# A change to a kernel

A Trainium2 kernel in Tile. Each change is traced through the code before it is run; then its result is given, and at the end why.

## The inputs

From the reference program:

~~~python
D_MODEL = 1024
BATCH = 1
SEQ = 256
DEPTH = 2
D_MIX = D_MODEL
HEAD_DIM = 64
A_HEADS = 4
A_WIDTH = A_HEADS * HEAD_DIM
A_CHUNK = 128
B_HEADS = 8
B_DK = 64
B_DV = 64
B_WIDTH = B_HEADS * B_DV
B_CONV = 4
B_CHUNK = 64
C_HEADS = 4
C_DK = 32
C_DV = 64
C_KEY = C_HEADS * C_DK
C_WIDTH = C_HEADS * C_DV
C_RANK = 16
C_TAU = 16.0
C_CHUNK = 64
D_FF = 2816
ALPHA = (2.0 * DEPTH) ** 0.25
BETA_INIT = (8.0 * DEPTH) ** -0.25
EPS = 1e-5
SPLITS = (A_WIDTH, A_WIDTH,
          3 * B_WIDTH, B_WIDTH, B_HEADS, B_HEADS,
          C_KEY, C_KEY, C_WIDTH, C_WIDTH, C_RANK)
D_IN = sum(SPLITS)
DEPTH_2 = 1
MIX_WIDTH = D_MODEL
A_WIDTH_2 = MIX_WIDTH // 2
B_WIDTH_2 = MIX_WIDTH - A_WIDTH_2
A_HEADS_2 = A_WIDTH_2 // HEAD_DIM
B_HEADS_2 = B_WIDTH_2 // (2 * HEAD_DIM)
DIL_PATTERNS = ((128, 1), (512, 4), (2048, 16))
BAND_BLOCK = 128
Q_BLOCK = 128
N_EXPERTS = 32
TOP_K = 4
D_FF_2 = D_MODEL
SWIGLU_LIMIT = 7.0
SWIGLU_ALPHA = 1.702
MOE_BLOCK = 128
RMS_EPS = 1e-6
def setup_inputs(seed=0):
    out = dict(first_inputs(seed))
    for name, value in second_inputs(seed + 1).items():
        if name != "x":
            out[name + "_2"] = value
    return out
def setup_inputs(seed=0):
    import zlib
    import numpy as np
    out = dict(_drawn_inputs(seed))
    spreads = {}
    factors = {'sgu_ln_g': 5.6,
     'sgu_ln_b': 8.0,
     'gla_gate_up': 2.705,
     'gla_gate_b': 5.015,
     'gla_norm_g': 2.787,
     'norm1_g_2': 3.433,
     'a_q_norm_g_2': 8.0,
     'a_k_norm_g_2': 8.0,
     'b_q_norm_g_2': 6.852,
     'b_k_norm_g_2': 6.672,
     'lambda_q1_2': 62.232,
     'lambda_k1_2': 200.0,
     'lambda_q2_2': 3.185,
     'diff_norm_g_2': 4.298,
     'b_router_2': 17.279,
     'b_gate_up_2': 38.856,
     'b_down_2': 48.944,
     'norm2_g_2': 2.814}
    for name, (base, spread) in spreads.items():
        noise = np.random.default_rng([zlib.crc32(name.encode()), seed]).standard_normal(out[name].shape)
        drawn = base * np.exp(spread * noise) if base else spread * noise
        out[name] = jnp.asarray(drawn.astype(out[name].dtype))
    for name, factor in factors.items():
        out[name] = (out[name] * factor).astype(out[name].dtype)
    return out
~~~

## The kernel

This version passes the check below. Parts that the changes do not touch are left out, as marked.

~~~python
import itertools
import math
from contextlib import ExitStack
import concourse.bass as bass
import concourse.tile as tile
from concourse import mybir
from concourse._compat import with_exitstack
F32 = mybir.dt.float32
F32R = mybir.dt.float32r
AF = mybir.ActivationFunctionType
OP = mybir.AluOpType
AX = mybir.AxisListType
PSUM = bass.MemoryType.PSUM
P = 128
D = 1024
KD = D // P
T = 256
# ... lines 18 to 21 left out
def drain(steps):
    for _ in steps:
        pass
def v8(x):
    return x.rearrange("p (h i) -> p h i", h=8)
class Kernel:
    def __init__(self, ctx, tc, a, out):
# ... lines 29 to 39 left out
        for name in ("wh", "wl"):
            setattr(self, name, pool(name, 4, reuse_waits="tile"))
# ... lines 42 to 44 left out
    def n(self, s):
        self.uid += 1
        return f"{s}_{self.uid}"
    def bank(self, tag="m"):
# ... lines 49 to 51 left out
    def consts(self):
        nc, c = self.nc, self.const
        with self.tc.tile_pool(name="cscratch", bufs=1) as tmp:
            self.make_consts(tmp)
        self.xn = [self.keep.tile([P, D], F32, name=f"xn{t}") for t in range(2)]
        self.xT = self.xp.tile([P, KD, 2 * T], F32R, tag="xT", name="xT")
    def make_consts(self, tmp):
# ... lines 59 to 61 left out
        self.ident = c.tile([P, P], F32, name="ident")
        nc.vector.tensor_scalar(self.ident, io, 0.0, None, op0=OP.is_equal)
# ... lines 64 to 66 left out
    def mix_consts(self, tmp, io):
        nc, c = self.nc, self.modp
        def iota(shape, pattern, base=0, mult=0, name=None):
# ... lines 70 to 76 left out
        self.same = c.tile([P, P], F32, name="same")
        nc.vector.tensor_scalar(self.same, f64, p64, None, op0=OP.is_equal)
        self.incl = c.tile([P, P], F32, name="incl")
        nc.vector.scalar_tensor_tensor(self.incl, io, 0.0, self.same, op0=OP.is_ge, op1=OP.mult)
        self.after = c.tile([P, P], F32, name="after")
        nc.vector.scalar_tensor_tensor(self.after, io, 0.0, self.same, op0=OP.is_lt, op1=OP.mult)
# ... lines 83 to 96 left out
        self.ms = c.tile([P, 64], F32, name="ms")
        nc.vector.tensor_scalar(self.ms, fi, pm, None, op0=OP.is_gt)
        f16 = iota([P, 8], [[16, 8]], name="f16")
        lo = tmp.tile([P, 8], F32, name="lo16")
        nc.vector.tensor_scalar(lo, f16, pc, None, op0=OP.is_le)
# ... lines 102 to 154 left out
    def row_into(self, r, src, queue=None):
        (queue or self.nc.gpsimd).dma_start(r, bass.AP(tensor=src.tensor, offset=src.offset, ap=[[0, P], [1, src.shape[-1]]]))
    def rows(self, pool, src, width, name, queue=None):
# ... lines 158 to 179 left out
    def to_T(self, src, t, ks=range(KD), psum=None, halves=None):
        nc = self.nc
        ks = list(ks)
        for at in range(0, len(ks), 4):
# ... lines 184 to 211 left out
    def up_pieces(self, w1, w3, c, small=False):
        src = [w[:, c * 256 : (c + 1) * 256].rearrange("(k p) f -> p k f", p=P) for w in (w1, w3)]
# ... lines 214 to 217 left out
    def up_ahead(self, w1, w3, small=False, low=None):
        halves = self.up_pieces(w1, w3, 0, small)
        return halves, (self.split(x, low) for x in halves[0])
    def ffn(self, w1, w3, w2, ln_g, ln_b, defer=2, extra=2, ahead=None, then=None, hook={}, after=None):
# ... lines 222 to 225 left out
        with self.tc.tile_pool(name=self.n("ffn"), bufs=2, reuse_waits="tile") as pool:
            acc = [[self.bank() for _ in range(2)] for _ in range(2)]
            def up(c):
                halves, hl = ahead if c == 0 else (self.up_pieces(w1, w3, c), None)
# ... lines 230 to 258 left out
            def down(c, gT):
                r = self.piece(w2[c * 256 : (c + 1) * 256, :].rearrange("(k p) f -> p k f", p=P))
                late = c >= NCH - defer
                pools = (pool, "dh", 2 * extra), (pool, "dl", 2 * extra)
                for j in range(2):
                    h, l = self.split(r[:, j : j + 1], pools=pools if c >= NCH - extra else None)
                    if late:
                        kept.append((gT, j, h, l))
                    for t in range(1 if late else 2):
                        for q in range(2):
                            products(gT, j, t, q, h, l, c == 0 and j == 0, (c in (0, NCH - 1)) and j == 1)
                        if c == 0 and j == 1:
                            self.residual(acc[t], t, 2.0 * ALPHA)
# ... lines 272 to 302 left out
    def natural_parts(self, srcs, n, q, low=None):
        r = self.raw_half()
        v = r[:, : 4 * n].rearrange("p (k f) -> p k f", k=4)
        at = 0
# ... lines 307 to 360 left out
    def mixing(self, l, ahead, after):
        nc, a, tc = self.nc, self.a, self.tc
        cols = lambda c0, c1: a["w_in"][l][:, c0:c1]
        with tc.tile_pool(name=self.n("mix"), bufs=1, reuse_waits="tile") as mp, tc.tile_pool(name=self.n("md"), bufs=1, space=bass.MemoryType.DRAM) as dp:
# ... lines 365 to 406 left out
            drain(fill)
# ... lines 408 to 415 left out
            def products(ks, t, qs):
                for k in ks:
                    xh, xl = (self.xT[:, k, at + t * P : at + (t + 1) * P] for at in (0, T))
                    for q in qs:
                        h, lo = (x[:, 0, q * 512 : (q + 1) * 512] for x in hl[k - 2])
# ... lines 421 to 446 left out
    def out_gemm(self, acc, w, xT, ks, first, last, scale=None, gain=None):
        nc = self.nc
        for k0 in ks:
# ... lines 450 to 452 left out
            for j in range(2):
                h, lo = self.split(r[:, j : j + 1])
# ... lines 455 to 472 left out
    def gate_out(self, o, gate, heads, dst):
        nc = self.nc
        hv = lambda x: x.rearrange("p (h i) -> p h i", h=heads)
        sq = self.b2("osq")[:, : heads * 64]
# ... lines 477 to 479 left out
        nc.vector.tensor_tensor(sq, o, gate, op=OP.mult)
# ... lines 481 to 574 left out
        S = [None] * 4
# ... lines 576 to 621 left out
    def unit(self, x, bias):
        nc = self.nc
        sq = self.b4("sq").rearrange("p (b i) -> p b i", b=4)
# ... lines 625 to 649 left out
    def ada(self, r, pool):
# ... lines 651 to 655 left out
        src = a["b_ada_2"]
        nc.gpsimd.dma_start(br, bass.AP(tensor=src.tensor, offset=src.offset + r * 2048, ap=[[512, 4], [0, 32], [1, 512]]))
        acc = pool.tile([P, 4, 512], F32, tag="ada", name=self.n("ada"))
# ... lines 659 to 688 left out
    def mod_out(self):
        self.mods = self.ctx.enter_context(self.tc.tile_pool(name="mods", bufs=1, space=bass.MemoryType.DRAM)).tile([3, 4, 512], F32, name="mods")
# ... lines 691 to 693 left out
    def mod_row(self, r, ix):
        src = self.mods[ix // 2, 2 * (ix % 2) : 2 * (ix % 2) + 2].rearrange("a f -> (a f)")
# ... lines 696 to 716 left out
        for at, val in ((2.0, math.log(2.0)), (3.0, math.log(1.5))):
# ... lines 718 to 723 left out
    def mod_norm(self, t, src, A, B, h, sq, halves=None):
        nc = self.nc
        ss = self.sp.tile([P, 1], F32, tag="mn_s", name=self.n("mn_s"), bufs=2)
        nc.scalar.activation(sq, src, AF.Square, accum_out=ss)
        r = self.rstd(self.sp, ss, 1e-6, scale=1.0 / D)
        hs = [slice(q * 512, (q + 1) * 512) for q in range(2)]
        for s in hs:
            nc.vector.tensor_tensor(h[:, s], src[:, s], A[:, s], op=OP.mult)
        for s in hs:
            nc.vector.scalar_tensor_tensor(h[:, s], h[:, s], r, B[:, s], op0=OP.mult, op1=OP.add)
        self.to_T(h, t, halves=halves)
    def attention_loads(self, ap):
        nc, a = self.nc, self.a
        gt = ap.tile([P, P], F32, name="gt")
        nc.gpsimd.memset(gt, 0.0)
        for i, name in enumerate(("a_q_norm_g_2", "a_k_norm_g_2", "b_q_norm_g_2", "b_k_norm_g_2")):
            for c in range(2):
                nc.sync.dma_start(gt[i : i + 1, c * 64 : c * 64 + 64], a[name])
        lq = ap.tile([P, 4, 64], F32, name="lq")
        for i, name in enumerate(("lambda_q1_2", "lambda_k1_2", "lambda_q2_2", "lambda_k2_2")):
            self.row_into(lq[:, i], a[name][0], nc.sync)
        dg = self.rows(ap, a["diff_norm_g_2"][0], 128, "dg", nc.sync)
        self.att_par = gt, lq, dg
    def route_loads(self, pool, scratch):
        nc, a = self.nc, self.a
        wr = scratch.tile([P, KD, 32], F32, name="wr")
        nc.gpsimd.dma_start(wr, a["w_router_2"][0].rearrange("(k p) e -> p k e", p=P))
        br = self.rows(pool, a["b_router_2"][0], 32, "br")
        w = pool.tile([P, KD, 2, 32], F32R, name="wrs")
        nc.scalar.activation(w[:, :, 0], wr, AF.Copy)
        nc.vector.tensor_tensor(w[:, :, 1], wr, w[:, :, 0].bitcast(F32), op=OP.subtract)
        self.route_par = br, w.rearrange("p k s e -> p k (s e)")
    def attention(self, after_norm, scratch, ob, ahead):
        nc, a = self.nc, self.a
        with self.tc.tile_pool(name="att", bufs=1, reuse_waits="tile") as ap:
            gt, lq, dg = self.att_par
            s01, s23, x2 = self.slot(), self.slot(), self.slot([P, KD, 2 * T], F32R)
# ... lines 761 to 778 left out
            nc.tensor.transpose(b[:, :P], gt, self.ident)
# ... lines 780 to 788 left out
            nc.vector.scalar_tensor_tensor(nlam, ls[:, 1:2], -0.2, ls[:, 0:1], op0=OP.add, op1=OP.subtract)
            nc.vector.tensor_scalar(dg, dg, 0.8, None, op0=OP.mult)
            def qk(i, w, col):
                out = qkT[i]
                sq = square(squares[i] if i in squares else scratch())
                nc.scalar.activation(sq, w, AF.Square)
                ss = ap.tile([P, 16], F32, tag="qss", name=self.n("qss"), bufs=2)
                nc.vector.tensor_reduce(ss, sq.rearrange("p t (h i) -> p (t h) i", h=8), AX.X, OP.add)
                r = self.rstd_wide(ap, ss, 1e-6, 1.0 / 64)
                nc.vector.tensor_tensor(sq.rearrange("p t (h i) -> p (t h) i", h=8), w.rearrange("p t (h i) -> p (t h) i", h=8),
                                        r[:, :, None].to_broadcast([P, 16, 64]), op=OP.mult)
                def turn():
                    for t in range(2):
                        b = self.bank()
                        for p in range(4):
                            nc.tensor.transpose(b[:, p * P : (p + 1) * P], sq[:, t, p * P : (p + 1) * P], self.ident)
                        nc.scalar.activation(out[:, :, t * P : (t + 1) * P], b.rearrange("p (a i) -> p a i", a=4), AF.Copy, scale=gcol[:, col : col + 1])
                return out, turn
            def values(i, v):
                w = self.natural([cols(i)], 512)
                for t in range(2):
                    nc.scalar.activation(v[t], w[:, t], AF.Copy)
                return v
            parts = ((0, slice(0, P)), (1, slice(P, 384)))
            def scores(q, k, rows, p, bias):
# ... lines 814 to 817 left out
                probs.append(s)
# ... lines 819 to 827 left out
            def transposed(s):
                b = self.bank()
                for i in range(3):
                    nc.tensor.transpose(b[:, i * P : (i + 1) * P], s[:, i * P : (i + 1) * P], self.ident)
                eT = ap.tile([P, 384], F32, tag="eT", name=self.n("eT"), bufs=3)
                nc.scalar.activation(eT, b[:, :384], AF.Copy)
                return eT
            kept = {}
            def a_scores(p):
                for hd in (2 * p, 2 * p + 1):
                    s, den = scores(qa, ka, slice(hd % 2 * 64, hd % 2 * 64 + 64), p, self.biasA[:, hd])
                    for t, cs in parts:
                        nc.vector.tensor_scalar(s[:, cs], s[:, cs], den[:, t : t + 1], None, op0=OP.mult)
                    kept[hd] = s
            def a_values(p):
                eT = [transposed(kept[2 * p + c]) for c in range(2)]
                o = self.bank()
                for c in range(2):
                    r, hd = slice(c * 64, c * 64 + 64), 2 * p + c
# ... lines 847 to 849 left out
                hi, lo = xk(p)[:, 0:T], xk(p)[:, T:]
                nc.scalar.activation(hi, o[:, :T], AF.Copy)
                nc.vector.tensor_tensor(lo, o[:, :T], hi.bitcast(F32), op=OP.subtract)
            def b_scores(hd):
                s0, d0 = scores(qb, kb, slice(0, 64), hd, self.biasB[:, hd])
                s1, d1 = scores(qb, kb, slice(64, 128), hd, self.biasB[:, hd])
                nc.vector.tensor_scalar(d1, d1, nlam, None, op0=OP.mult)
                for t, cs in parts:
                    nc.vector.tensor_scalar(s0[:, cs], s0[:, cs], d0[:, t : t + 1], None, op0=OP.mult)
                    nc.vector.scalar_tensor_tensor(s0[:, cs], s1[:, cs], d1[:, t : t + 1], s0[:, cs], op0=OP.mult, op1=OP.add)
                kept[hd] = s0
            def b_values(hd):
# ... lines 862 to 867 left out
                oc = slice(hd * P, (hd + 1) * P)
# ... lines 869 to 874 left out
            def b_turn(t):
                b = self.bank()
                for k in range(4):
                    nc.tensor.transpose(b[:, k * P : (k + 1) * P], ob[t][:, k * P : (k + 1) * P], self.ident)
                v = b.rearrange("p (k i) -> p k i", k=4)
                hi = xT2[4][:, :, t * P : (t + 1) * P]
                nc.scalar.activation(hi, v, AF.Copy)
                nc.vector.tensor_tensor(xT2[4][:, :, T + t * P : T + (t + 1) * P], v, hi.bitcast(F32), op=OP.subtract)
            def at(*steps):
                stages.append(lambda: [f(*x) for f, *x in steps])
            qb, turn = qk(3, w3, 2)
            at(), at((turn,))
            w4 = self.natural([cols(4)], 512)
            self.rows2 = after_norm()
            gain2 = self.gain_rows(self.rows2[0], "norm2_g_2", scratch())
            next(gain2)
            kb, turn = qk(4, w4, 3)
            at(), at((turn,))
            next(gain2)
            values(5, vb)
            at((b_scores, 0)), at((b_scores, 1))
            w0 = self.natural([cols(0)], 512)
            qa, turn = qk(0, w0, 0)
            at((b_values, 0), (b_scores, 2)), at((turn,), (b_values, 1))
            w1 = self.natural([cols(1)], 512)
            ka, turn = qk(1, w1, 1)
            at((b_scores, 3), (b_values, 2)), at((turn,))
# ... lines 902 to 908 left out
            acc = [self.wide() for _ in range(2)]
            at((a_scores, 1)), at((a_values, 0)), at((a_scores, 2)), at((a_values, 1), (a_scores, 3))
            at((a_values, 2)), at((a_values, 3))
            drain(self.out_gemm(acc, a["w_out_2"][0], xk, (4, 6, 0), True, False, 1.0, g1))
            r = self.scaled(self.piece(a["w_out_2"][0][2 * P : 4 * P, :].rearrange("(k p) f -> p k f", p=P)), g1)
            hl = [self.split(r[:, j : j + 1]) for j in range(2)]
            for t in range(2):
                for q in range(2):
                    for k in (2, 3):
                        xh, xl = (xk(k)[:, o + t * P : o + (t + 1) * P] for o in (0, T))
                        h, lo = (x[:, 0, q * 512 : (q + 1) * 512] for x in hl[k - 2])
                        for x, w, stop in ((xh, h, False), (xh, lo, False), (xl, h, k == 3)):
                            nc.tensor.matmul(acc[t][:, q], x, w, start=False, stop=stop, skip_group_check=True)
        return acc
    def moe_consts(self):
        nc, c = self.nc, self.const
        self.i64 = c.tile([P, 64], F32, name="i64")
        nc.gpsimd.iota(self.i64, pattern=[[1, 64]], base=0, channel_multiplier=0, allow_small_or_imprecise_dtypes=True)
        self.before = c.tile([P, P], F32, name="before")
        nc.vector.tensor_tensor(self.before, self.causal, self.ident, op=OP.subtract)
        self.ones = c.tile([P, P], F32, name="ones")
        nc.vector.memset(self.ones, 1.0)
        self.eye32 = c.tile([P, 32], F32, name="eye32")
        nc.vector.tensor_reduce(self.eye32, self.ident.rearrange("p (j e) -> p e j", j=4), AX.X, OP.add)
    def route(self, mp, acc, rb):
        nc, a = self.nc, self.a
        E = 32
        br, wr = self.route_par
        x3 = self.raw2.tile([P, KD, 2 * T], F32R, tag="raw2", name=self.n("xT3"))
        halves = [x3[:, 0:4], x3[:, 4:8]]
        self.prefetch(5)
        self.moe_tiles()
        b = self.bank()
# ... lines 942 to 948 stand in the diff
                nc.tensor.matmul(c, wr[:, k], x, start=(k == 0), stop=(k == KD - 1))
            lt = mp.tile([64, 2 * P], F32, name=self.n("lT"))
# ... lines 951 to 956 stand in the diff
        ix = mp.tile([P, 2, 8], mybir.dt.uint32, name="ix")
        for t in range(2):
            nc.vector.tensor_tensor(lg[:, t], w[:, t], br, op=OP.add)
            nc.vector.max(top[:, t], lg[:, t])
            nc.vector.max_index(ix[:, t], top[:, t], lg[:, t])
        ixf = mp.tile([P, 2, 8], F32, name="ixf")
        nc.vector.tensor_copy(ixf, ix)
        one, mask = self.one, self.mask
        wide = lambda x: x.to_broadcast([P, 2, 4, E])
        nc.vector.tensor_tensor(one, wide(self.i64[:, None, None, :E]), wide(ixf[:, :, 0:4, None]), op=OP.is_equal)
        nc.vector.tensor_reduce(mask, one.rearrange("p t j e -> p t e j"), AX.X, OP.add)
        b = self.bank()
        nc.tensor.matmul(b[:, 0:E], self.before, mask[:, 0], start=True, stop=True)
        nc.tensor.matmul(b[:, E : 2 * E], self.before, mask[:, 1], start=True, stop=False)
        nc.tensor.matmul(b[:, E : 2 * E], self.ones, mask[:, 0], start=False, stop=True)
        pv = self.place
        nc.vector.scalar_tensor_tensor(pv, b[:, : 2 * E].rearrange("p (t e) -> p t e", t=2), 1.0, mask, op0=OP.add, op1=OP.mult)
        nc.vector.tensor_scalar(pv, pv, -1.0, None, op0=OP.add)
    def gates(self):
        nc, mo, top, one, mask, E = self.nc, self.sp, self.top, self.one, self.mask, 32
        neg = mo.tile([P, 2], F32, name="neg")
        nc.vector.tensor_scalar(neg, top[:, :, 0], -1.0, None, op0=OP.mult)
        ex, den = mo.tile([P, 2, 4], F32, name="ex"), mo.tile([P, 2], F32, name="den")
# ... lines 980 to 982 left out
        nc.vector.tensor_tensor(ex, ex, den[:, :, None].to_broadcast([P, 2, 4]), op=OP.mult)
        nc.vector.tensor_tensor(one, one, ex[:, :, :, None].to_broadcast([P, 2, 4, E]), op=OP.mult)
        nc.vector.tensor_reduce(self.gate, one.rearrange("p t j e -> p t e j"), AX.X, OP.add)
# ... lines 986 to 988 left out
        cnt = mo.tile([P, E + 1], F32, name="cnt")
        nc.vector.tensor_copy(cnt[:, :E], c)
        nc.vector.tensor_reduce(cnt[:, E:], cnt[:, :E], AX.X, OP.max)
        self.cnt = mo.tile([P, E + 1], mybir.dt.int32, name="cnti")
        nc.vector.tensor_copy(self.cnt, cnt)
    def moe_order(self):
        for e in range(33):
            if e < 32:
                yield from ((self.gu_piece(e, i), (0, 2)) for i in range(4))
            if e:
                yield from ((self.dn_piece(e - 1, q), (0, 2, 3, 4) if e == 32 and q else (0, 4)) for q in range(2))
    def gu_piece(self, e, i):
        x = self.a["w_gate_up_2"][0]
        if isinstance(e, int):
            return x[e][i * 256 : (i + 1) * 256, :].rearrange("(p j) f -> p j f", j=2)
        return x[bass.ds(e, 1), i * 256 : (i + 1) * 256, :].rearrange("o (p j) f -> p (o j) f", j=2)
# ... lines 1005 to 1009 left out
    def slot(self, shape=(P, 4096), dtype=F32):
        return self.slotp.tile(list(shape), dtype, tag="slot", name=self.n("slot"))
    def moe_slots(self):
        self.turn = itertools.count()
        while True:
            for name in ("rawE", "xp", "slotp", "raw", "slotp", "raw", "raw2", "slotp", "raw2"):
                if name == "raw":
                    yield self.raw_pair()
                else:
                    tag = {"xp": "xT", "slotp": "slot"}.get(name, name)
                    yield getattr(self, name).tile([P, 4096], F32, tag=tag, name=self.n("rawm"))
    def prefetch(self, n, queue=None):
        for _ in range(n):
            (src, cuts), r = next(self.order), next(self.slots)
            v = r.rearrange("p (k f) -> p k f", k=src.shape[1])
            for k0, k1 in itertools.pairwise(cuts):
                (queue or self.nc.sync).dma_start(v[:, k0:k1], src[:, k0:k1])
            self.ready.append(v)
    def moe_piece(self, src):
        if src is not None:
            v = self.raw_pair().rearrange("p (k f) -> p k f", k=src.shape[1])
            self.nc.sync.dma_start(v, src)
            return v
        if not self.ready:
# ... lines 1034 to 1061 stand in the diff
                j = slice(32 * (2 * b + c), 32 * (2 * b + c) + 32)
                nc.tensor.matmul(gu[c * 64 : c * 64 + 64, b], sel[j], self.bgu[j], start=True, stop=False)
        for i in range(4):
            r = self.moe_piece(src(i))
            for j in range(2):
                k = 2 * i + j
# ... lines 1068 to 1074 stand in the diff
        nc.scalar.activation(s, g, AF.Sigmoid, scale=1.702)
        nc.vector.tensor_scalar(u, gu[:, 1], 7.0, -7.0, op0=OP.min, op1=OP.max)
        nc.vector.scalar_tensor_tensor(u, u, 1.0, g, op0=OP.add, op1=OP.mult)
        nc.vector.tensor_tensor(u, u, s, op=OP.mult)
    def act_T(self, td):
        av = self.mu.rearrange("p (m s) -> p s m", s=4)
        for s in range(4):
            self.nc.tensor.transpose(td[:, s * P : (s + 1) * P], av[:, s], self.ident)
# ... lines 1083 to 1113 stand in the diff
            for c in range(2):
                cs = slice(c * 512, (c + 1) * 512)
                if c:
                    nc.scalar.activation(self.xn[t][:, cs], acc[t][c], AF.Copy)
                else:
                    nc.vector.tensor_copy(self.xn[t][:, cs], acc[t][c])
                nc.sync.dma_start(self.out[0, t * P : (t + 1) * P, cs], self.xn[t][:, cs])
    def overflow(self, acc):
        nc, tc, a, mo = self.nc, self.tc, self.a, self.mo2
        most = nc.values_load(self.cnt[0:1, 32:33], min_val=0, max_val=T)
        with tc.If(most > 64):
            with tc.For_i(0, 32, 1) as e:
                have = nc.values_load(self.cnt[0:1, bass.ds(e, 1)], min_val=0, max_val=T)
                def part(r):
                    sel = mo.tile([P, 64], F32, tag="osel", name=self.n("osel"))
                    nc.vector.tensor_copy(sel, self.eye32[:, bass.ds(e, 1)].to_broadcast([P, 64]))
                    pl = mo.tile([P, 2, 1], F32, tag="opl", name=self.n("opl"))
                    gt = mo.tile([P, 2, 1], F32, tag="ogt", name=self.n("ogt"))
# ... lines 1132 to 1146 stand in the diff
                with tc.If(have > 128):
                    part(2)
                    part(3)
# ... lines 1150 to 1221 stand in the diff
        self.moe_consts()
        self.load_x()
        ffn = lambda l, i, ln, **k: self.ffn(a[f"ffn{i}_w1"][l], a[f"ffn{i}_w3"][l], a[f"ffn{i}_w2"][l], a[f"ln{ln}_g"][l], a[f"ln{ln}_b"][l], ahead=self.ahead, **k)
        to_ffn = lambda l, i: lambda: self.up_ahead(a[f"ffn{i}_w1"][l], a[f"ffn{i}_w3"][l], low=nc.gpsimd)
        columns = lambda srcs, n: lambda: (None, (x for q in range(2) for x in self.natural_parts(srcs, n, q, nc.gpsimd)))
        def with_ada(r, f, *x, loads=lambda: None, **k):
            with tc.tile_pool(name=self.n("ada"), bufs=1, reuse_waits="tile") as pool:
                steps = self.ada(r, pool)
                f(*x, hook={c: lambda c=c: (next(steps, None), c == 1 and loads()) for c in range(11)}, **k)
        self.ahead = None
        for l in range(2):
            with tc.tile_pool(name=self.n("par"), bufs=1) as pool:
                w = a["w_in"][l]
                with_ada(2 * l, ffn, l, 1, 1, loads=lambda: self.mixing_loads(l, pool), after=columns([w[:, 2560:2832], w[:, 3344:3360]], 288))
# ... lines 1236 to 1241 left out
        rb = self.dense.enter_context(tc.tile_pool(name="rowp", bufs=1, side="right", reuse_waits="tile"))
        rows = lambda *ixs: [self.mod_row(rb.tile([P, D], F32, tag=f"row{i}", name=f"row{ix}"), ix) for i, ix in enumerate(ixs)]
        rows1 = rows(1, 0)
        h = [rb.tile([P, D], F32, tag=f"h{t}", name=f"h{t}") for t in range(2)]
        with tc.tile_pool(name="bias", bufs=1, side="right", reuse_waits="tile") as bp:
            scratch = lambda: bp.tile([P, D], F32, tag="sq", name=self.n("sq"))
            self.route_loads(rb, bp)
            self.attention_loads(bp)
            gain1 = self.gain_rows(rows1[0], "norm1_g_2", scratch())
            next(gain1)
            ffn(1, 2, 3, defer=2, extra=1, after=columns([a["w_in_2"][0][:, 1536:2048]], 512), then=lambda t: self.mod_norm(t, self.xn[t], *rows1, h[t], scratch()),
                hook={3: lambda: self.second_consts(bp), 5: lambda: next(gain1)})
# ... lines 1254 to 1256 left out
        with tc.tile_pool(name="route", bufs=1, reuse_waits="tile") as rt:
            self.route(rt, acc, rb)
        self.dense.close()
        self.prefetch(1)
        with tc.tile_pool(name="mo2", bufs=1, side="right", reuse_waits="tile") as self.mo2:
            self.moe()
class Gdn:
    def __init__(self, kernel):
        self.k, self.nc, self.mp, self.dp = kernel, kernel.nc, kernel.mp, kernel.dp
        self.b2, self.b4, self.bank, self.held = kernel.b2, kernel.b4, kernel.bank, kernel.held
    def gates(self, n1, dtb, nega):
# ... lines 1268 to 1276 left out
        nc.vector.scalar_tensor_tensor(lb, xg[:, :, 0:8], 0.0, e[:, :, 0:8], op0=OP.min, op1=OP.subtract)
# ... lines 1278 to 1284 left out
        for t in range(2):
            for c, lhs in enumerate((k.incl, k.after, k.half[:, 0], k.half[:, 1])):
# ... lines 1287 to 1292 left out
        for t in range(2):
# ... lines 1294 to 1300 left out
            self.Fs.append(v8(self.held("F", "Fs", 4)))
            self.Fi.append(v8(self.held("F", "Fi", 4)))
            nc.gpsimd.tensor_tensor(self.Fs[t], d, bc(k.ms[:, None, :], [P, 8, 64]), op=OP.mult)
            nc.gpsimd.tensor_tensor(self.Fi[t], d, bc(k.mi[:, None, :], [P, 8, 64]), op=OP.mult)
    def pairs(self, A, B, t, out):
        banks = [self.bank()[:, :256].rearrange("p (a i) -> p a i", a=4) for _ in range(2)]
        for p in range(4):
            for c in range(2):
                for h in range(2):
                    r, cs = slice(h * 64, h * 64 + 64), slice(c * 64, c * 64 + 64)
                    self.nc.tensor.matmul(banks[h][cs, p], A[t][r, p, cs], B[t][r, p, cs], start=True, stop=True)
        for h in range(2):
            self.nc.vector.tensor_tensor(out[:, h::2], banks[h], out[:, h::2], op=OP.mult)
    def triangles(self, K):
# ... lines 1315 to 1319 left out
        for t in range(2):
            Bo = self.Bo[t]
            self.pairs(K, K, t, Bo)
            bd = v8(self.b2("bd"))
            nc.vector.tensor_tensor(bd.rearrange("p h (b i) -> p h b i", b=4), Bo.rearrange("p h (b i) -> p h b i", b=4),
                                    bc(self.k.m4[:, None, :, None], [P, 8, 4, 16]), op=OP.mult)
            nc.vector.tensor_reduce(self.Bc[:, t], bd.rearrange("p h (b i) -> p h i b", b=4), AX.X, OP.add)
            nc.scalar.dma_start(self.s1[:, t * P : (t + 1) * P, :].rearrange("h p i -> p h i"), self.Bc[:, t])
            nc.gpsimd.tensor_tensor(Bo, Bo, bd, op=OP.subtract)
    def diagonal(self):
# ... lines 1330 to 1344 left out
        for w, starts in ((4, (0, 8)), (8, (0,))):
            for s in starts:
                first, second = slice(s, s + w), slice(s + w, s + 2 * w)
# ... lines 1348 to 1350 left out
                nc.vector.tensor_tensor(v, row(Q[:, first, first]), col(Bl[:, first, second]), op=OP.mult)
                nc.vector.tensor_reduce(M, v, AX.X, OP.add)
                nc.vector.tensor_tensor(v, row(M), col(Q[:, second, second]), op=OP.mult)
                nc.vector.tensor_reduce(Q[:, first, second], v, AX.X, OP.add, negate=True)
# ... lines 1355 to 1366 left out
    def natural(self, vT):
        nc, k, ea = self.nc, self.k, self.ea
        self.X, self.kd = [], []
        for t in range(2):
            X, kd = v8(self.b4("X")), v8(self.held("kd", "kd", 2))
            b = self.bank()
            for p in range(4):
                nc.tensor.transpose(b[:, p * P : (p + 1) * P], vT[:, p, t * P : (t + 1) * P], k.ident)
            nc.scalar.activation(X[:, :, 0:64], v8(b), AF.Copy)
            b = self.bank()
            for p in range(4):
                nc.tensor.transpose(b[:, p * P : (p + 1) * P], self.K[t][:, p], k.ident)
            nc.vector.tensor_tensor(X[:, :, 64:128], v8(b), bc(ea[:, t, 0, :, None], [P, 8, 64]), op=OP.mult)
            nc.vector.tensor_tensor(kd, v8(b), bc(self.kdf[:, t, :, None], [P, 8, 64]), op=OP.mult)
            self.X.append(X)
            self.kd.append(kd)
    def expand(self, m, t):
        E = self.b4("E").rearrange("p (h i) -> p h i", h=8)
# ... lines 1385 to 1387 left out
    def solve(self, rest):
        nc, X = self.nc, self.X
        NT, z = [], []
        for t in range(2):
            E = self.expand(1, t)
# ... lines 1393 to 1395 left out
            NT.append(v8(self.b4("NT")))
# ... lines 1397 to 1399 left out
            nc.scalar.activation(NT[t][64:128, :, 64:128], v8(b)[64:128], AF.Copy)
            rest()
        for t in range(2):
            z.append(v8(self.b4("z")))
        for step in range(3):
            for t in range(2):
                for q in range(2):
                    b = self.bank()
                    bv = b.rearrange("p (h i) -> p h i", h=4)
                    hs = slice(4 * q, 4 * q + 4)
                    for h in range(4):
                        nc.tensor.matmul(bv[:, h], NT[t][:, 4 * q + h], (z if step else X)[t][:, 4 * q + h], start=True, stop=True)
                    nc.vector.tensor_tensor(z[t][:, hs], X[t][:, hs], bv, op=OP.subtract)
                rest()
        self.Ut, self.WT = [], []
        for t in range(2):
            E = self.expand(0, t)
# ... lines 1417 to 1419 left out
            self.Ut.append(self.held("KQ", "Ut", 4))
            nc.scalar.activation(self.Ut[t], b, AF.Copy)
# ... lines 1422 to 1425 left out
            self.WT.append(self.held("F", "WT", 4).rearrange("p (a i) -> p a i", a=4))
            nc.scalar.activation(self.WT[t], b.rearrange("p (a i) -> p a i", a=4), AF.Copy)
            rest()
    def scan(self, rest):
        nc, mp, ea = self.nc, self.mp, self.ea
        Sbd = [self.b2("Sbd").rearrange("p (a i) -> p a i", a=4) for _ in range(2)]
# ... lines 1432 to 1482 left out
def kernel(**inputs):
# ... lines 1484 to 1495 left out
    for i, (shape, dtype) in enumerate(_OUTS):
        dt = _mybir.dt.from_np(_np.dtype(dtype))
        outs.append(nc.dram_tensor(f"out_{i}_dram", shape, dt, kind="ExternalOutput").ap())
# ... lines 1499 to 1503 left out
~~~

## The check

Each version is built for the chip and then run in the instruction-level simulator with its race detector on. The run must end, and the outputs must be finite and agree with the reference within bounds. A version can fail by a data race, a semaphore race, a deadlock, NaN or inf, wrong values, a read of memory that it has not written, or a refusal by the build. The simulator fills memory that was never written with NaN and refuses most reads of bytes that still belong to an earlier tile. Tile gives a tile its slot at its first write; tiles of one tag take their slots in the order in which the code first writes them, while other ready work may be reordered; a deadlock over slots is found when the kernel is built. The race detector takes semaphore waits and drains, with what follows from them, as order. Queue order serves between TensorE's matmuls and transposes, except in the row-tile case below; on another engine it does not order a compute instruction's write after an earlier compute instruction's read, whatever the distance. It also counts as data races, when nothing orders them, two engines on one PSUM bank and 32-partition quadrant, reads included; two matmuls from different row tiles of one tiling mode into one bank and quadrant; and two Pool instructions in which different Q7 cores both read or both write the same 16 partitions, the cores being counted from each operand's start partition. A wait on an engine's compute instruction covers its earlier compute instructions. Most reads of SBUF or PSUM bytes last written under another tensor's name are refused, padding included.

## Change 1, to the kernel above

~~~diff
--- before.py
+++ after.py
@@ -942,7 +942,8 @@
         w = b[:, : 2 * E].rearrange("p (t e) -> p t e", t=2)
         for t in range(2):
             src = acc[t].rearrange("p a b -> p (a b)")
-            self.mod_norm(t, src, *self.rows2, self.h2[t], rb.tile([P, D], F32, tag=f"h{t}", name=self.n("sq")), halves)
+            h2 = rb.tile([P, D], F32, tag=f"h{t}", name=self.n("h2"))
+            self.mod_norm(t, src, *self.rows2, h2, self.h2[0][t], halves)
             c = self.bank()[0:64, : 2 * P]
             for k in range(KD):
                 x = halves[k // 4].rearrange("p k (s t i) -> p k s t i", s=2, t=2)[:, k % 4, :, t]
@@ -951,6 +952,8 @@
             nc.scalar.activation(lt, c, AF.Copy)
             for s in range(2):
                 nc.tensor.matmul(w[:, t], lt[:, s * P : (s + 1) * P], self.eye32[0:64], start=(s == 0), stop=(s == 1))
+            nc.scalar.activation(self.h2[0][t], h2, AF.Copy)
+            nc.gpsimd.tensor_tensor(self.h2[1][t], h2, self.h2[0][t].bitcast(F32), op=OP.subtract)
             nc.scalar.activation(self.xn[t], src, AF.Copy)
         lg = mp.tile([P, 2, E], F32, name="lgt")
         top = self.top
@@ -1034,28 +1037,21 @@
             self.prefetch(1)
         return self.ready.pop(0)
     def gather(self, place, n):
-        for t in range(2):
-            self.nc.vector.tensor_tensor(self.oh[:, t, :n], self.i64[:, None, :].to_broadcast([P, n, 64]), place[t][:, :, None].to_broadcast([P, n, 64]), op=OP.is_equal)
-        return self.mo2.tile([P, KD, 4 * 64], F32, tag="XT", name=self.n("XT"), bufs=1), self.oh
-    def tokens(self, XT, lo, hi, k0, w):
+        oh = self.oh = self.mo2.tile([P, 2, 4, 64], F32R, tag="oh", name=self.n("oh"), bufs=2)
+        for t in range(2):
+            self.nc.vector.tensor_tensor(oh[:, t, :n], self.i64[:, None, :].to_broadcast([P, n, 64]), place[t][:, :, None].to_broadcast([P, n, 64]), op=OP.is_equal)
+        return oh
+    def tokens(self, lo, hi, k0, w):
         nc = self.nc
         at = self.oh.rearrange("p t e s -> p t (e s)")
         wv = w.rearrange("p a (b c) -> p (a b) c", b=2)[:, :, lo:hi]
         for k in range(4):
             i, j = divmod(k0 + k, 2)
-            for t in range(2):
-                h = self.h2[t].rearrange("p (i m j) -> p i j m", i=4, j=2)[:, i, j]
-                nc.tensor.matmul(wv[:, k], h, at[:, t, lo:hi], start=(t == 0), stop=(t == 1))
-        nc.scalar.activation(XT[:, k0 : k0 + 4, lo:hi], wv, AF.Copy)
-    def gated(self, oh, gate, n):
-        G = []
-        for t in range(2):
-            g = self.mo2.tile([P, 4, 2, 64], F32, tag=f"G{t}", name=self.n("G"), bufs=1)
-            for d in range(2):
-                self.nc.gpsimd.tensor_tensor(g[:, :n, d], oh[:, t, :n], gate[t][:, :, None].to_broadcast([P, n, 64]), op=OP.mult)
-            G.append(g)
-        return G
-    def gate_up(self, gu, src, sel, XT):
+            for n, (x, t) in enumerate(itertools.product(self.h2, range(2))):
+                h = x[t].rearrange("p (i m j) -> p i j m", i=4, j=2)[:, i, j]
+                nc.tensor.matmul(wv[:, k], h, at[:, t, lo:hi], start=(n == 0), stop=(n == 3))
+        nc.scalar.activation(self.XT[:, k0 : k0 + 4, lo:hi], wv, AF.Copy)
+    def gate_up(self, gu, src, sel, e):
         nc = self.nc
         for b in range(2):
             for c in range(2):
@@ -1068,7 +1064,7 @@
                 for b in range(2):
                     for c in range(2):
                         f0 = b * 1024 + c * 512
-                        nc.tensor.matmul(gu[c * 64 : c * 64 + 64, b], XT[:, k], r[:, j, f0 : f0 + 512], start=False, stop=(k == KD - 1))
+                        nc.tensor.matmul(gu[c * 64 : c * 64 + 64, b], self.XT[:, k, e * 64 : e * 64 + 64], r[:, j, f0 : f0 + 512], start=False, stop=(k == KD - 1))
             yield
         g, u, s = self.mg, self.mu, self.ms
         nc.vector.tensor_scalar(g, gu[:, 0], 7.0, None, op0=OP.min)
@@ -1083,31 +1079,57 @@
         self.nc.scalar.activation(self.aT, td.rearrange("p (s c i) -> p s c i", s=4, c=2), AF.Copy)
     def down(self, td, src, sel):
         nc = self.nc
-        for c in range(2):
-            nc.tensor.matmul(td[c * 64 : c * 64 + 64], sel[0:32], self.bd[:, c * 512 : (c + 1) * 512], start=True, stop=False)
         for q in range(2):
             r = self.moe_piece(src(q))
             for s in range(4):
                 for c in range(2):
                     nc.tensor.matmul(td[c * 64 : c * 64 + 64], self.aT[:, s, q], r[:, s, c * 512 : (c + 1) * 512],
-                                     start=False, stop=(q == 1 and s == 3))
-                if s % 2:
+                                     start=(q == 0 and s == 0), stop=(q == 1 and s == 3))
+                if s + 4 * q == 0:
+                    for c in range(2):
+                        nc.tensor.matmul(td[c * 64 : c * 64 + 64], sel[32 * c : 32 * c + 32], self.bd[32 * c : 32 * c + 32], start=False, stop=False)
+                if s % 2 and s + 4 * q < 7:
                     yield
-        nc.vector.tensor_tensor(self.ms, td, self.g2, op=OP.mult)
-    def gates_T(self, tg, G):
-        nc = self.nc
-        for t in range(2):
-            nc.tensor.transpose(tg[:, t * P : (t + 1) * P], G[t].rearrange("p d s -> p (d s)"), self.ident)
-        nc.scalar.activation(self.GT, tg[:, :T], AF.Copy)
+        yield
+    def places_T(self, tg, oh, gate):
+        nc = self.nc
+        at = [oh[:, t].bitcast(F32) for t in range(2)]
+        for t in range(2):
+            for c in range(2):
+                nc.tensor.matmul(tg[c * 64 : c * 64 + 64, t * P : (t + 1) * P], at[t], self.ident, start=True, stop=True)
+        for t in range(2):
+            for c in range(2):
+                nc.tensor.matmul(tg[c * 64 : c * 64 + 64, T : T + 1], at[t], gate[t], start=(t == 0), stop=(t == 1))
+        nc.scalar.activation(self.PT, tg[:, :T], AF.Copy)
+        nc.vector.tensor_copy(self.gs, tg[:, T : T + 1])
     def back(self, acc, first, last):
         nc = self.nc
         for t in range(2):
             for c in range(2):
                 r = slice(c * 64, c * 64 + 64)
-                nc.tensor.matmul(acc[t][c], self.GT[r, t * P : (t + 1) * P], self.ms[r, :], start=first, stop=first or last, skip_group_check=True)
+                nc.tensor.matmul(acc[t][c], self.PT[r, t * P : (t + 1) * P], self.ms[r, :], start=first, stop=first or last, skip_group_check=True)
         if first:
             for t in range(2):
                 self.residual(acc[t], t, 1.0)
+    def finish(self, acc, td):
+        nc = self.nc
+        for q in range(2):
+            fs = slice(q * 256, (q + 1) * 256)
+            nc.vector.scalar_tensor_tensor(self.ms[:, fs], td[:, fs], self.gs, self.g2[:, fs], op0=OP.mult, op1=OP.mult)
+        for q in range(2):
+            fs = slice(q * 256, (q + 1) * 256)
+            for t in range(2):
+                for c in range(2):
+                    r = slice(c * 64, c * 64 + 64)
+                    nc.tensor.matmul(acc[t][c][:, fs], self.PT[r, t * P : (t + 1) * P], self.ms[r, fs], start=False, stop=True, skip_group_check=True)
+            for t in range(2):
+                for c in range(2):
+                    cs = slice(c * 512 + q * 256, c * 512 + q * 256 + 256)
+                    if c:
+                        nc.scalar.activation(self.xn[t][:, cs], acc[t][c][:, fs], AF.Copy)
+                    else:
+                        nc.vector.tensor_copy(self.xn[t][:, cs], acc[t][c][:, fs])
+                    (nc.scalar if c else nc.sync).dma_start(self.out[0, t * P : (t + 1) * P, cs], self.xn[t][:, cs])
     def leave(self, acc):
         nc = self.nc
         for t in range(2):
@@ -1132,15 +1154,15 @@
                     for t in range(2):
                         nc.vector.tensor_scalar(pl[:, t], self.place[:, t, bass.ds(e, 1)], -64.0 * r, None, op0=OP.add)
                         nc.vector.tensor_copy(gt[:, t], self.gate[:, t, bass.ds(e, 1)])
-                    XT, oh = self.gather([pl[:, t] for t in range(2)], 1)
+                    oh = self.gather([pl[:, t] for t in range(2)], 1)
                     gu, td = self.wide(), self.wide()
                     for k0 in (0, 4):
-                        self.tokens(XT, 0, 64, k0, gu)
-                    G = self.gated(oh, [gt[:, t] for t in range(2)], 1)
-                    drain(self.gate_up(gu, lambda i: self.gu_piece(e, i), sel, XT[:, :, :64]))
+                        self.tokens(0, 64, k0, gu)
+                    drain(self.gate_up(gu, lambda i: self.gu_piece(e, i), sel, 0))
                     self.act_T(td[:, 0])
                     drain(self.down(td[:, 1], lambda q: self.dn_piece(e, q), sel))
-                    self.gates_T(td[:, 0], [g[:, 0] for g in G])
+                    self.places_T(td[:, 0], oh[:, :, 0], [gt[:, t] for t in range(2)])
+                    nc.vector.scalar_tensor_tensor(self.ms, td[:, 1], self.gs, self.g2, op0=OP.mult, op1=OP.mult)
                     self.back(acc, False, True)
                 with tc.If(have > 64):
                     part(1)
@@ -1150,72 +1172,74 @@
             self.leave(acc)
     def moe_tiles(self):
         nc, a, E = self.nc, self.a, 32
-        H = [self.wh.tile([P, 1024], F32, tag="wh", name=self.n("wh")) for _ in range(4)]
-        L = [self.wl.tile([P, 1024], F32, tag="wl", name=self.n("wl")) for _ in range(4)]
-        self.h2 = H[:2]
-        self.mu = H[2][:, 0:512]
-        self.aT = H[3][:, 0:512].rearrange("p (s c i) -> p s c i", s=4, c=2)
-        self.GT = H[3][:, 512 : 512 + T]
-        self.bgu, self.g2 = L[0][:, 0:512], L[0][:, 512:]
-        self.bd = L[1][0:32, :]
-        self.mg, self.ms = L[2][:, 0:512], L[2][:, 512:]
-        self.oh = L[3][:, 0:512].rearrange("p (t e s) -> p t e s", t=2, e=4)
+        tiles = lambda pool, tag, dtype: [pool.tile([P, 1024], dtype, tag=tag, name=self.n(tag)) for _ in range(2)]
+        self.h2 = tiles(self.wh, "wh", F32R), tiles(self.wl, "wl", F32R)
+        (m, b), (g, x) = tiles(self.wh, "wh", F32), tiles(self.wl, "wl", F32)
+        self.mu = m[:, 0:512]
+        self.aT = m[:, 512:].rearrange("p (s c i) -> p s c i", s=4, c=2)
+        self.bgu, self.g2 = b[:, 0:512], b[:, 512:]
+        self.mg, self.ms = g[:, 0:512], g[:, 512:]
+        self.bd = x[:, 0:512]
         at = 512
         for name, shape in (("one", (4, E)), ("mask", (E,)), ("gate", (E,)), ("place", (E,)), ("top", (8,))):
             n = 2 * math.prod(shape)
-            x = L[3][:, at : at + n]
-            setattr(self, name, x.rearrange("p (t j e) -> p t j e", t=2, j=4) if len(shape) == 2 else x.rearrange("p (t e) -> p t e", t=2))
+            v = x[:, at : at + n]
+            setattr(self, name, v.rearrange("p (t j e) -> p t j e", t=2, j=4) if len(shape) == 2 else v.rearrange("p (t e) -> p t e", t=2))
             at += n
         for j in range(4):
             nc.sync.dma_start(self.bgu[32 * j : 32 * j + 32], a["b_gate_up_2"][0][:, j * 512 : (j + 1) * 512])
-        nc.sync.dma_start(self.bd, a["b_down_2"][0])
+        for c in range(2):
+            nc.sync.dma_start(self.bd[32 * c : 32 * c + 32], a["b_down_2"][0][:, c * 512 : (c + 1) * 512])
         for c in range(2):
             g = self.mods[2, 2 + c]
             nc.sync.dma_start(self.g2[c * 64 : c * 64 + 64], bass.AP(tensor=g.tensor, offset=g.offset, ap=[[0, 64], [1, 512]]))
     def moe(self):
+        mo = self.mo2
+        self.XT = mo.tile([P, KD, 4 * 64], F32, name="XT")
+        self.gs = mo.tile([P, 1], F32, name="gs")
+        self.PT = mo.tile([P, T], F32, name="PT")
         with self.tc.manual_schedule(engines={mybir.EngineType.PE}):
             acc = self.experts()
-        self.leave(acc)
         self.overflow(acc)
     def experts(self):
         listed = lambda i: None
         sel = lambda e: self.eye32[:, e : e + 1].to_broadcast([P, 64])
         of = lambda x, e: [x[:, t, e : e + 4] for t in range(2)]
         gu, td = self.wide(), self.wide()
-        XT, oh = self.gather(of(self.place, 0), 4)
+        ohs = [self.gather(of(self.place, 0), 4)]
         for k0, w in ((0, gu), (4, td)):
-            self.tokens(XT, 0, 64, k0, w)
-        for e in range(34):
-            if e < 32:
-                up = self.gate_up(gu, listed, sel(e), XT[:, :, (e % 4) * 64 : (e % 4) * 64 + 64])
-                next(up)
+            self.tokens(0, 64, k0, w)
+        for e in range(33):
+            j = (e - 1) % 4
+            up = self.gate_up(gu, listed, sel(e), e % 4) if e < 32 else iter(range(4))
+            next(up)
             if e == 0:
                 self.gates()
             if e == 1:
                 acc = [[self.bank() for _ in range(2)] for _ in range(2)]
             if e > 1:
-                self.back(acc, e == 2, e == 33)
-            if e < 32:
-                next(up)
-            if 0 < e < 33:
-                self.gates_T(td[:, 0], [g[:, (e - 1) % 4] for g in G])
-            if e < 32:
-                drain(up)
-                if e % 4 == 0:
-                    G = self.gated(oh, of(self.gate, e), 4)
+                self.back(acc, e == 2, False)
+            next(up)
+            if e:
+                self.act_T(td[:, 0])
+            next(up)
+            if e:
+                self.places_T(td[:, 0], ohs[(e - 1) // 4][:, :, j], [self.gate[:, t, e - 1 : e] for t in range(2)])
+            drain(up)
             if e == 0:
                 for k0, w in ((0, td), (4, gu)):
-                    self.tokens(XT, 64, 256, k0, w)
-            if 0 < e < 33:
-                more = e % 4 == 3 and e < 31
-                dn = self.down(td[:, 1], listed, sel(e - 1))
-                if more:
-                    XT, oh = self.gather(of(self.place, e + 1), 4)
-                for i, _ in enumerate(dn):
-                    if more and i in (1, 2):
-                        self.tokens(XT, 0, 256, 4 * i - 4, gu)
+                    self.tokens(64, 256, k0, w)
+                continue
+            more = e % 4 == 3 and e < 31
+            dn = self.down(td[:, 1], listed, sel(e - 1))
+            if more:
+                ohs.append(self.gather(of(self.place, e + 1), 4))
+            for i, _ in enumerate(dn):
+                if more and i in (1, 2):
+                    self.tokens(0, 256, 4 * i - 4, gu)
             if e < 32:
-                self.act_T(td[:, 0])
+                self.nc.vector.scalar_tensor_tensor(self.ms, td[:, 1], self.gs, self.g2, op0=OP.mult, op1=OP.mult)
+        self.finish(acc, td[:, 1])
         return acc
     def run(self):
         tc, nc, a, ctx = self.tc, self.nc, self.a, self.ctx
~~~

### Trace

**Step 1. Hunks in order.**
- `route`: the normed rows go to an `rb` tile `h2` (tag `h{t}`). `self.h2[0][t]` is the Square scratch, then takes a rounded copy; `self.h2[1][t]` takes the remainder on Pool.
- `gather`: `oh` becomes an F32R tile in `mo2`, tag `oh`, bufs 2. `tokens` runs four F32R matmuls per k into `self.XT`. `gated` goes.
- `gate_up`: reads `self.XT[:, k, e*64 : e*64+64]`.
- `down`: the first aT matmul starts; the bias comes second, from rows `32c`. `places_T` replaces `gates_T`; `finish` is new.
- `overflow`: uses the new helpers.
- `moe_tiles`: the eight wh/wl tiles are re-divided; `bd` is [64, 512].
- `moe`/`experts`: XT, gs and PT are fixed tiles; the loop is 33 trips with `act_T` moved.

**Step 2. Is `h2` complete before use in `route`?** `mod_norm` fills `h` by halves on VectorE, and `to_T` reads it. Square writes scratch into `self.h2[0][t]`, whose values nobody reads; the later `AF.Copy` overwrites all 1024 columns. Pool then reads `h2` and the bitcast hi, both SBUF and all starting at partition 0, and writes all of lo. GpSimd never touches PSUM here. The three accesses to `self.h2[0][t]` are tile accesses, so Tile adds the waits. `rb` closes after `route`, and the Pool read is a traced accessor of that tile.

**Step 3. Do wh and wl have room?** Each tag asks for exactly four [P, 1024] tiles in four slots: hi0, hi1, m, b and lo0, lo1, g, x. First writes on wh are b (the `bgu` DMA), hi0, hi1, m; on wl they are x (`bd`), lo0, lo1, g. None waits for another of the new eight, and the printed code calls no `split` afterwards. The small arrays in x end at 512 + 2·(128+32+32+32+8) = 976, within 1024.

**Step 4. Is `tokens` right?** `itertools.product(self.h2, range(2))` gives hi0, hi1, lo0, lo1, with start at n=0 and stop at n=3. Each k finishes its group before the next start in that bank, so clearing bits does not harm the finished sums. The selector is 0/1, exact in F32R, and hi+lo restores the row closely. Both operands are F32R, written as F32R by ACT, Pool and VectorE. The stationary slice has step 2; the Trainium skill does not state a rule against that for this dtype, so some risk stays. Output is 128 partitions, [P, 64], [P, 192] or [P, 256], inside a 256-column half bank.

**Step 5. Can the `oh` slots run out, or `self.oh` point at the wrong group?** Group 0 is allocated before the loop, group 1 at e=3, group 2 at e=7, the last (group 7) at e=27. `places_T` uses `ohs[(e-1)//4]`; group 0 is last read at e=4, so group 2 at e=7 waits only on earlier PE work. Group 1 is read last at e=8, after group 2 exists, which needs two slots, and there are two. `tokens` at e=0 uses group 0 and at e=3 group 1, the latest gather each time.

**Step 6. First trips by hand.** e=0: `gate_up` writes mu; `tokens(64, 256)` fills the rest of XT; `continue`. e=1: after two yields `act_T` transposes mu of expert 0 into `td[:, 0]` and ACT copies aT; after the third yield `places_T` reuses `td[:, 0]`; the drain then overwrites mu, after the transposes. `down` fills `td[:, 1]`, and ms = td·gs·g2. e=2: `back` reads PT and ms of expert 0, before `places_T` rewrites PT and before the drain puts the sigmoid into ms. The lag is consistent.

Middle, e=3: `down` yields at s=1, s=3, q=1 s=1 and the end, four trips; i=1 and 2 give k0 = 0 and 4. XT is rewritten after `gate_up(3)`'s matmuls.

Last, e=32: `iter(range(4))` serves three `next` calls; `back` adds expert 30, `places_T` and `down` serve 31, and `finish` adds it. Piece order is four gate-up, then two down of e-1, as `moe_order` gives.

**Step 7. `places_T` algebra and banks.** `at[t]` is [128, 64] F32, ident [128, 128]: the output is the one-hot transposed, at partitions 64c. Each start clears bits over two quadrants, not data, so earlier columns stay. Column T opens at t=0 and accumulates at t=1; c=0 and c=1 lie in different quadrants. gs then has the gate per slot, zero for empty slots. ACT reads `tg[:, :T]` and VectorE reads column T of the same bank. Would that be a collision? Tile serializes any same-bank pair of two engines within a tensor, so the reads are ordered.

**Step 8. Bias in `down`.** eye32 is 1 where p % 32 == e, so `sel[32:64]` picks row e of the second copy, and `bd[32+e]` holds columns 512 onward of `b_down_2`. All 64 rows read are loaded. Row tiles 0 and 32 both write `td[:, 1]`: is that the row-tile race? c=0 writes partitions 0–63 and c=1 64–127, so no bank × quadrant is shared. Against the 128-row aT matmuls the tiling mode differs, so they are not two row tiles of one mode. The group starts on s=0 per c, before its bias, so the bias accumulates.

**Step 9. `finish`.** One PSUM input (td), gs a [P, 1] scalar, g2 in SBUF: legal on VectorE. Matmuls with q=1 write the bank that ACT or VectorE reads for q=0; the columns are disjoint but the bank is one, and the PSUM skill page names that a collision if unordered. Each `acc[t][c]` is one tile, so the same serialization covers it. start=False adds to bits set by earlier `back` calls. `back`'s c-halves come from different row tiles but go to different banks `acc[t][c]`; the same holds here.

**Step 10. Output written twice.** If overflow is taken, `leave` writes `out` on sync after `finish` wrote half on the ACT queue. Queues do not order that. But `leave` first rewrites `xn`, which must wait for the earlier DMAs' completion, so the second DMA follows the first landing.

**Step 11. Overflow and space.** `gather(…, 1)` writes `oh[:, t, :1]`; `tokens(0, 64)` and `oh[:, :, 0]` read only that. XT columns 0–63 are rewritten before `gate_up(…, 0)`. ms is formed after `places_T` sets gs. In `mo2`, 8+4 KiB becomes 8+4+1 KiB and a scalar; growth is small, and the total cannot be formed.

**Step 12. Weighing.** No fault was found. The riskiest new access is the split read/write of one acc bank in `finish`, closed because `acc[t][c]` is a single tile whose bank Tile serializes across engines. What remains is the strided F32R stationary operand, which the build could refuse, and the unseen space total. The forecast is a pass.

Verdict before the run: it passes the check (chance of passing: 80 in 100).

### Result

The version passed the check. It also gave the right result on a Trainium2 chip.

## Why change 1 passed

A near version failed with a data race:

~~~text
PsumBankConflict: PSUM bank conflict (core 0): PE WRITE(w_1917_11511) and the earlier PE WRITE(w_1917_11511) both use PSUM bank 7, partitions 0-31, and nothing orders them: the earlier instruction is PE instruction #6648 and engine PE is only synchronized with PE instructions through #6637. PSUM collision: two Tensor Engine matmuls from different row tiles (stationary operands at SBUF partitions 0 and 32, tiling mode 32x64) write the same PSUM bank quadrant (partitions 0-63 and 0-63) without ordering. The PE array runs different row tiles of one tiling mode concurrently; on trn2 this is NRT error 1004 (PSUM_COLLISION) at 4 or more fp32 columns per matmul and silently wrong sums at 1-2 column [cut]
~~~

From that version to this one (the hunks that bear on the fault; 3 others are left out):

~~~diff
--- before.py
+++ after.py
@@ -1038,6 +1038,8 @@
         return self.ready.pop(0)
     def gather(self, place, n):
-        for t in range(2):
-            self.nc.vector.tensor_tensor(self.oh[:, t, :n], self.i64[:, None, :].to_broadcast([P, n, 64]), place[t][:, :, None].to_broadcast([P, n, 64]), op=OP.is_equal)
+        oh = self.oh = self.mo2.tile([P, 2, 4, 64], F32R, tag="oh", name=self.n("oh"), bufs=2)
+        for t in range(2):
+            self.nc.vector.tensor_tensor(oh[:, t, :n], self.i64[:, None, :].to_broadcast([P, n, 64]), place[t][:, :, None].to_broadcast([P, n, 64]), op=OP.is_equal)
+        return oh
     def tokens(self, lo, hi, k0, w):
         nc = self.nc
@@ -1085,14 +1087,12 @@
                                      start=(q == 0 and s == 0), stop=(q == 1 and s == 3))
                 if s + 4 * q == 0:
-                    for i in range(4):
-                        c, f0 = i // 2, i % 2 * 256
-                        nc.tensor.matmul(td[c * 64 : c * 64 + 64, f0 : f0 + 256], sel[32 * i : 32 * i + 32], self.bd[32 * i : 32 * i + 32],
-                                         start=False, stop=False)
+                    for c in range(2):
+                        nc.tensor.matmul(td[c * 64 : c * 64 + 64], sel[32 * c : 32 * c + 32], self.bd[32 * c : 32 * c + 32], start=False, stop=False)
                 if s % 2 and s + 4 * q < 7:
                     yield
         yield
-    def places_T(self, tg, j, gate):
-        nc = self.nc
-        at = [self.oh[:, t, j].bitcast(F32) for t in range(2)]
+    def places_T(self, tg, oh, gate):
+        nc = self.nc
+        at = [oh[:, t].bitcast(F32) for t in range(2)]
         for t in range(2):
             for c in range(2):
@@ -1180,5 +1180,5 @@
         self.bgu, self.g2 = b[:, 0:512], b[:, 512:]
         self.mg, self.ms = g[:, 0:512], g[:, 512:]
-        self.bd, self.PT = x[:, 0:256], x[:, 256:512]
+        self.bd = x[:, 0:512]
         at = 512
         for name, shape in (("one", (4, E)), ("mask", (E,)), ("gate", (E,)), ("place", (E,)), ("top", (8,))):
@@ -1189,6 +1189,6 @@
         for j in range(4):
             nc.sync.dma_start(self.bgu[32 * j : 32 * j + 32], a["b_gate_up_2"][0][:, j * 512 : (j + 1) * 512])
-        for j in range(4):
-            nc.sync.dma_start(self.bd[32 * j : 32 * j + 32], a["b_down_2"][0][:, j * 256 : (j + 1) * 256])
+        for c in range(2):
+            nc.sync.dma_start(self.bd[32 * c : 32 * c + 32], a["b_down_2"][0][:, c * 512 : (c + 1) * 512])
         for c in range(2):
             g = self.mods[2, 2 + c]
@@ -1207,5 +1207,5 @@
         of = lambda x, e: [x[:, t, e : e + 4] for t in range(2)]
         gu, td = self.wide(), self.wide()
-        self.gather(of(self.place, 0), 4)
+        ohs = [self.gather(of(self.place, 0), 4)]
         for k0, w in ((0, gu), (4, td)):
             self.tokens(0, 64, k0, w)
@@ -1225,5 +1225,5 @@
             next(up)
             if e:
-                self.places_T(td[:, 0], j, [self.gate[:, t, e - 1 : e] for t in range(2)])
+                self.places_T(td[:, 0], ohs[(e - 1) // 4][:, :, j], [self.gate[:, t, e - 1 : e] for t in range(2)])
             drain(up)
             if e == 0:
@@ -1234,5 +1234,5 @@
             dn = self.down(td[:, 1], listed, sel(e - 1))
             if more:
-                self.gather(of(self.place, e + 1), 4)
+                ohs.append(self.gather(of(self.place, e + 1), 4))
             for i, _ in enumerate(dn):
                 if more and i in (1, 2):
~~~

The easiest place to break was the bias in `down`. It comes from 32-row stationary operands, and the row tile follows the operand's start partition. The rule, stated by the PSUM skill page and the message: different row tiles of one tiling mode may not write one bank and quadrant unordered, and queue order does not help.

The passing lines use `sel[32 * c : 32 * c + 32]` with output `td[c * 64 : c * 64 + 64]`. Row tile 0 writes partitions 0–63 and row tile 32 writes 64–127, so they share no quadrant.

The near version looped `for i in range(4)` with `c, f0 = i // 2, i % 2 * 256`. There i=0 and i=1 start at partitions 0 and 32, and both write partitions 0–63 of the one bank, in different column halves. That matches the message: operands at 0 and 32, mode 32x64, partitions 0–63 and 0–63. It gives instruction ids but no source line; among the printed lines only i=0 with i=1 fits. Disjoint columns do not help. The reshaped `self.bd` and its two DMAs make two 512-column pieces possible.

The near version also kept one `oh`: the gather at e=3 would overwrite expert 3's one-hot before `places_T` reads it at e=4. Two buffers and `ohs` prevent that; its effect on values was not run.

The trace in hindsight. Step 8 decided it: it asked the row-tile question and closed it with "c=0 writes partitions 0–63 and c=1 64–127". Step 5 closed the `oh` difference: group 0 is last read at e=4 and group 1 at e=8, so two buffers serve.

One false detail, in step 1: "`bd` is [64, 512]"; `self.bd = x[:, 0:512]` spans 128 partitions, of which rows 0–63 are loaded. Step 8 counts the loaded rows rightly.

Recounts hold: 976 columns, four yields, gathers at e=3 to e=27, 12 to 13 KiB.

The pass settles step 4's stride-2 F32R operand and step 11's unformed space total, for this build. Steps 7 and 9 rest on Tile's same-bank serialization.

To carry over. When a matmul is split into pieces whose stationary operands start at different 32-row partitions, list each piece's row tile, tiling mode, bank and output quadrants; unordered pieces from different row tiles of one tiling mode must share no bank and quadrant, and disjoint columns are not enough.
